# A change to a kernel

A Trainium2 kernel in raw Bass. Each change is traced through the code before it is run; then its result is given, and at the end why.

## The inputs

From the reference program:

~~~python
D_MODEL = 2048
BATCH = 1
SEQ = 256
DEPTH = 1
D_HGRN = D_MODEL // 2
HGRN_HEAD_DIM = 128
HGRN_HEADS = D_HGRN // HGRN_HEAD_DIM
D_CONV = D_MODEL - D_HGRN
D_MIX = D_HGRN + D_CONV
CONV_WIDTH = 3
CHUNK = 64
D_FF = -(-8 * D_MODEL // (3 * 256)) * 256
EPS = 1e-6
SPLIT_SIZES = (D_HGRN, D_HGRN, D_HGRN, D_HGRN, D_HGRN, D_CONV, D_CONV, D_CONV)
D_IN_PROJ = sum(SPLIT_SIZES)
SPLIT_OFFSETS = [int(o) for o in np.cumsum(SPLIT_SIZES)[:-1]]
N_HEADS_MLA = 8
Q_LORA_RANK = 512
KV_LORA_RANK = 512
QK_NOPE_DIM = 128
QK_ROPE_DIM = 64
QK_HEAD_DIM = QK_NOPE_DIM + QK_ROPE_DIM
V_HEAD_DIM = 128
MLA_WIDTH = N_HEADS_MLA * V_HEAD_DIM
N_HEADS_SB = 8
SB_HEAD_DIM = 128
SB_WIDTH = N_HEADS_SB * SB_HEAD_DIM
D_FF_2 = -(-8 * D_MODEL // (3 * 256)) * 256
D_IN = Q_LORA_RANK + KV_LORA_RANK + QK_ROPE_DIM + 3 * SB_WIDTH + 2 * D_MODEL
Q_BLOCK = 128
ROPE_THETA = 10000.0
_drawn_inputs = setup_inputs
def setup_inputs(seed=0):
    out = dict(first_inputs(seed))
    for name, value in second_inputs(seed + 1).items():
        if name != "x":
            out[name + "_2"] = value
    return out
def setup_inputs(seed=0):
    import zlib
    import numpy as np
    out = dict(_drawn_inputs(seed))
    spreads = {}
    factors = {'hgrn_norm_w': 6.934,
     'ffn_norm_w': 4.356,
     'final_norm_w': 2.677,
     'g_norm1_2': 7.138,
     'g_norm2_2': 4.209,
     'g_q_latent_2': 8.0,
     'g_kv_latent_2': 8.0,
     'g_q_head_2': 8.0,
     'g_k_head_2': 8.0}
    for name, (base, spread) in spreads.items():
        noise = np.random.default_rng([zlib.crc32(name.encode()), seed]).standard_normal(out[name].shape)
        drawn = base * np.exp(spread * noise) if base else spread * noise
        out[name] = __import__('jax').numpy.asarray(drawn.astype(out[name].dtype))
    for name, factor in factors.items():
        out[name] = (out[name] * factor).astype(out[name].dtype)
    return out
~~~

## The kernel

This version passes the check below. Parts that the changes do not touch are left out, as marked.

~~~python
from contextlib import ExitStack
import numpy as np
import concourse.bass as bass
from concourse import mybir
F32 = mybir.dt.float32
F32R = mybir.dt.float32r
U8 = mybir.dt.uint8
ALU = mybir.AluOpType
ACT = mybir.ActivationFunctionType
AX_X = mybir.AxisListType.X
ds = bass.ds
P = 128
S = 256
TT = S // P
D = 2048
KT = D // P
NB = 512
CK = 2
RING = 4
ADA_RING = 2
EPS = 1e-6
# ... lines 22 to 25 left out
GH_HEADS = 2
GROUPS = HEADS // GH_HEADS
GW = GH_HEADS * P
LEVELS = 7
NOPE, ROPE, VD = 128, 64, 128
QH = NOPE + ROPE
LAT = 512
C_PE, C_SB, C_GA = 2 * LAT, 2 * LAT + ROPE, 2 * LAT + ROPE + 3 * DH
# ... lines 34 to 51 left out
def shape_constants():
# ... lines 53 to 55 left out
    before = (r < t).astype(np.float32)
# ... lines 57 to 63 left out
    half = ROPE // 2
# ... lines 65 to 72 left out
        self.eng, self.sem, self.n, self.shift = eng, sem, 0, 0
    def done(self, ins):
        ins.then_inc(self.sem, 1)
        self.n += 1
        self.eng.wait_ge(self.sem, self.n + self.shift)
    def enter(self, i, first, per):
        self.shift, self.start, self.per = (i - first) * per, self.n, per
# ... lines 80 to 82 left out
def build_program(nc, a, out):
    V, A, T = nc.vector, nc.scalar, nc.tensor
    with ExitStack() as ctx:
        def sb(name, shape, dt=F32, stack=ctx):
            return stack.enter_context(nc.sbuf_tensor(name, shape, dt))
        def sem(name):
            return ctx.enter_context(nc.semaphore(name))
# ... lines 90 to 93 left out
        op_hi = sb("op_hi", [P, KT, S], F32R)
        op_lo = sb("op_lo", [P, KT, S], F32R)
# ... lines 96 to 112 left out
        small = sb("small", [P, 6, 32])
        mod = sb("mod", [P, KT])
        ident = plain[:, 0:P]
        after = plain[:, P:2 * P]
        ones = plain[:, 2 * P:3 * P]
        sbmask = plain[:, 3 * P:6 * P]
        parts = sb("parts", [P, 2, TT, 4])
# ... lines 120 to 127 left out
                sb(f"ya_gap{j}", [P, (56 + j) * P], stack=use)
                ya_lo.append(sb(f"ya_lo{j}", [P, HEADS // 2, S], F32R, stack=use))
        with ExitStack() as use:
# ... lines 131 to 138 stand in the diff
            shared = sb("shared", [P, S], stack=use)
        with ExitStack() as use:
            proj = sb("proj", [P, TT, 8256], stack=use)
        xw = proj[:, :, 6144:6144 + D]
# ... lines 143 to 146 left out
        with ExitStack() as use:
            xn = sb("xn", [P, TT, D], stack=use)
            stage = sb("stage", [P, 2, CK, S], stack=use)
            with ExitStack() as inner:
                wrow = sb("wrow", [P, D], stack=inner)
# ... lines 152 to 174 left out
        with ExitStack() as use:
# ... lines 176 to 179 left out
            f_hi = sb("f_hi", [P, 2, CK, S], F32R, stack=use)
            f_lo = sb("f_lo", [P, 2, CK, S], F32R, stack=use)
        with ExitStack() as use:
            with ExitStack() as inner:
                lat_hi = sb("lat_hi", [P, 8, S], F32R, stack=inner)
                lat_lo = sb("lat_lo", [P, 8, S], F32R, stack=inner)
            with ExitStack() as inner:
                m_q = sb("m_q", [P, TT, GH_HEADS, QH], stack=inner)
                m_k = sb("m_k", [P, TT, GH_HEADS, NOPE], stack=inner)
# ... lines 189 to 195 stand in the diff
                s_l = sb("s_l", [P, GH_HEADS, TRI], stack=inner)
                s_n = sb("s_n", [P, GH_HEADS, TRI], stack=inner)
            sb("under_xn", [P, TT * D], stack=use)
            with ExitStack() as inner:
                m_const = sb("m_const", [P, TRI + ROPE // 2], stack=inner)
                m_pos = sb("m_pos", [P, TT], mybir.dt.int32, stack=inner)
# ... lines 202 to 212 left out
        with ExitStack() as use:
            acc = use.enter_context(nc.psum_tensor("acc", [P, 2, TT, NB], F32))
            tp = use.enter_context(nc.psum_tensor("tp", [P, 2, NB], F32))
            aux = use.enter_context(nc.psum_tensor("aux", [P, 2, NB], F32))
# ... lines 217 to 220 left out
        s_const = sem("const_loaded")
        s_piece = [sem(f"x_piece{j}") for j in range(4)]
        s_ident, s_gain = sem("ident_loaded"), sem("gain_loaded")
        raw_ready = [sem(f"raw_ready{k}") for k in range(RING)]
        hi_ready, lo_ready = sem("hi_ready"), sem("lo_ready")
        chunk_used = sem("chunk_used")
        acc_free = [sem("acc_free0"), sem("acc_free1")]
        ada_ready = [sem(f"ada_ready{k}") for k in range(ADA_RING)]
        ada_used, ada_summed, ada_col, ada_kept = sem("ada_used"), sem("ada_summed"), sem("ada_col"), sem("ada_kept")
        s_act, s_dve = sem("act_step"), sem("dve_step")
        s_setup = sem("setup")
        sq_done, var_ready, root_ready, norm_ready = sem("squares_done"), sem("variance_ready"), sem("root_ready"), sem("norm_ready")
        tp_ready, stage_ready, op_ready = sem("transposed"), sem("stage_ready"), sem("operand_ready")
# ... lines 234 to 240 stand in the diff
        w_ada = chunks(a["w_ada_2"][0])
        CH, BL = {}, {}
        c = b = 0
        for name, nc_, nb_ in (("in1", 32, 4), ("in1b", 96, 0), ("out1", 32, 4), ("gu1", 176, 22), ("dn1", 88, 4),
                               ("in2", 25, 4), ("up", 14, 7), ("in2b", 40, 5),
                               ("in2c", 64, 8), ("pp", 32, 8), ("out2", 32, 4), ("gu2", 176, 22), ("dn2", 88, 4)):
# ... lines 247 to 249 left out
        OG = {}
# ... lines 251 to 254 left out
        def sp_chunk(sp, c, i, per, src, n=NB):
            if c >= RING or later(i):
                sp.wait_ge(lo_ready, i * per + c - RING + 1)
            sp.dma_start(raw[:, c % RING, :, 0:n], src).then_inc(raw_ready[c % RING], 16)
        def act_chunk(act, c, i, per, n=NB):
            k = c % RING
            act.wait_ge(raw_ready[k], i * (per // RING * 16) + 16 * (c // RING) + 16)
            if c >= RING or later(i):
                act.wait_ge(chunk_used, i * per + c - RING + 1)
            A.activation(hi[:, k, :, 0:n], raw[:, k, :, 0:n], ACT.Copy).then_inc(hi_ready, 1)
        def dve_chunk(dve, c, i, per, n=NB):
            k = c % RING
# ... lines 267 to 282 stand in the diff
                pe.wait_ge(acc_free[b % 2], i * (per // 2) + b // 2)
        def turns(eng, n, body):
# ... lines 285 to 288 left out
        def sp_pairs(sp, name, n, src, also=None):
# ... lines 290 to 306 left out
        def split_pairs(eng, chunk, name, n, readout, parts=8, at=None, feed=None):
# ... lines 308 to 323 left out
        def block_done(eng, name, i, m, parts=8):
            eng.wait_ge(chunk_used, i * (2 * parts) + CH[name] + parts * (m + 1))
        def norm_squares_only(act, n, t, src=None, into=None):
# ... lines 327 to 342 left out
        HALF = D // 2
        def part_squares(act, src, kind, t, j, c, junk, n):
            A.activation(junk[:, 0:c.stop - c.start], src[:, t, c], ACT.Square, accum_out=parts[:, kind, t, j:j + 1]).then_inc(part_done, 1)
            act.wait_ge(part_done, n)
        def root_table(act):
            A.activation(small[:, 4, 31:32], cols[:, 0:1], ACT.Sqrt)
        def act_norm_root(act, n, w):
            act.wait_ge(var_ready, n)
            A.activation(small[:, 3, 0:w], small[:, 2, 0:w], ACT.Sqrt).then_inc(root_ready, 1)
        def dve_norm_root(dve, cd, n, w):
            v, r, y, tmp = (small[:, j, 0:w] for j in (1, 2, 3, 4))
# ... lines 354 to 368 stand in the diff
                if G >= 2:
                    pe.wait_ge(stage_ready, CK * (G - 1))
                for kk in range(CK):
                    for t in range(TT):
                        col = (CK * g + kk) * P
# ... lines 374 to 376 left out
        def act_operand(act, g0, n, scale, bias=None, only=None):
            for g in range(n) if only is None else only:
                G = g0 + g
                act.wait_ge(tp_ready, G + 1)
                if G >= 2:
                    act.wait_ge(op_ready, G - 1)
                for kk in range(CK):
# ... lines 384 to 389 stand in the diff
                dve.wait_ge(stage_ready, CK * (G + 1))
                cd.done(V.tensor_copy(op_hi[:, kt:kt + CK], stage[:, G % 2]))
                V.tensor_tensor(op_lo[:, kt:kt + CK], stage[:, G % 2], op_hi[:, kt:kt + CK].bitcast(F32),
                                ALU.subtract).then_inc(op_ready, 1)
        def pe_fed(pe, op, n, src):
            pe_operand(pe, OG[op], n, src, only=range(min(2, n)))
            def feed(k):
                if 0 < k and k + 1 < n:
                    pe_operand(pe, OG[op], n, src, only=[k + 1])
# ... lines 399 to 420 stand in the diff
            def feed(k):
                if 0 < k < 7:
                    operand(k + 1)
                if k < 8:
                    pe.wait_ge(op_ready, OG[op] + k + 1)
            return feed
        def act_fed(act, op, n, scale, bias=None):
            return lambda k: act_operand(act, OG[op], n, scale, bias, only=[k]) if k < n else None
        def dve_fed(dve, cd, op, n):
            return lambda k: dve_operand(dve, cd, OG[op], n, 0, only=[k]) if k < n else None
# ... lines 431 to 457 left out
        def pe_ada(pe, n, i):
# ... lines 459 to 461 left out
            for f in range(4):
                mm = T.matmul(aux[:, 1, f:f + 1], ada_acc[:, f * P:(f + 1) * P], ones[:, 0:1], start=True, stop=True)
# ... lines 464 to 468 left out
        def dve_ada_at(dve, cd, n, ring, before=True):
# ... lines 470 to 475 left out
        def pe_ada_at(pe, n, before=True):
# ... lines 477 to 484 left out
        REC = (((4 * DH, ACT.Silu), (DH + NB, ACT.Copy), (2 * DH + NB, ACT.Copy)),
# ... lines 486 to 970 left out
        LEFT = (((op2_hi, op2_lo), 0), ((op2_hi, op2_lo), 2)) + tuple(((op_hi, op_lo), kt) for kt in (0, 2, 4, 6, 12, 14))
# ... lines 972 to 1100 left out
        AHEAD = 3
        def act_ahead(act, name, ks):
            for k in ks:
                act_chunk(act, CH[name] + k, 0, 16)
        def dve_ahead(dve, name, ks):
            for k in ks:
                dve_chunk(dve, CH[name] + k, 0, 16)
# ... lines 1108 to 1156 left out
        def dve_gu(dve, cd, n, feed, roots=None, begun=None):
            name, f = f"gu{n}", ff[n]
            product = lambda i: dve_product(dve, n, i, roots)
            ada_at = dve_ada_at(dve, cd, A_GU1 if n == 1 else A_GU2, ada_ring2, before=False)
            def pair(i, with_ada):
                if with_ada and not isinstance(i, int):
                    cd.enter(i, 1, 8)
                for m in range(2):
                    for k in range(8):
                        if m == 0 and not later(i):
                            feed(k)
                        if n == 1 or later(i) or m or k >= AHEAD:
                            dve_chunk(dve, CH[name] + 8 * m + k, i, 16)
                        if begun and not later(i) and m == 0 and k == 0:
                            begun()
                        if roots and not later(i) and m == 1 and k == 0:
                            norm_steps(dve, cd, roots)
                            for t in range(TT):
                                dve.sem_inc(norm_ready)
                        if m == 0 and k == 1 and later(i):
                            product(i - 1)
                        if with_ada:
                            ada_at(i, 8 * m + k)
                        elif n == 2 and isinstance(i, int) and 8 * m + k == 2:
                            dve_ada_keep(dve, ADA - 1, 0)
                if with_ada and not isinstance(i, int):
                    cd.leave(10 if n == 1 else 3)
            gu_turns(dve, n, pair)
# ... lines 1185 to 1195 left out
        def pe_gu(pe, n, feed):
            name = f"gu{n}"
            def at(with_ada):
                def f(i, k):
                    if with_ada:
                        pe_ada_at(pe, A_GU1 if n == 1 else A_GU2, before=False)(i, k)
                    elif n == 2 and isinstance(i, int) and k == 1:
                        pe_ada(pe, ADA - 1, 0)
                    if k == 3 and later(i):
                        pe_turn(pe, n, i - 1)
                return f
            gu_turns(pe, n, lambda i, with_ada: pe_pair(pe, name, i, at(with_ada), feed=feed))
            if n == 1:
                pe_ada(pe, A_DN1 - 1, 0)
        STEPS = 44
# ... lines 1211 to 1221 left out
        def sp_dn(sp, n, w):
            for j in range(STEPS):
# ... lines 1224 to 1228 left out
                q, kc = dn_at(j)
                for m in range(2):
                    c0 = (2 * q + m) * NB
# ... lines 1232 to 1235 left out
        def act_dn(act, n):
            f, c0 = ff[n], CH[f"dn{n}"]
            for j in range(STEPS):
                q, kc = dn_at(j)
# ... lines 1240 to 1256 left out
        def dve_dn(dve, cd, n, lo_done, readout, roots=None):
            f, c0 = ff[n], CH[f"dn{n}"]
            for j in range(STEPS):
                q, kc = dn_at(j)
                dve.wait_ge(f["sp"], j + 1)
                V.tensor_tensor(f_lo[:, j % 2], hid[:, 2 * kc:2 * kc + 2, :], f_hi[:, j % 2].bitcast(F32), ALU.subtract).then_inc(lo_done, 1)
# ... lines 1263 to 1270 left out
                s = j - 2
                if n == 1 and s >= 0:
                    if s < DN1_ADA:
# ... lines 1274 to 1279 stand in the diff
                    dve.wait_ge(s_row, 16)
                    dve.wait_ge(x_added, 2)
# ... lines 1282 to 1288 stand in the diff
            dve.wait_ge(ada_kept, kept)
            cd.done(V.scalar_tensor_tensor(out=mod[:], in0=ada[:, base:base + KT], scalar=1.0, in1=cols[:, gain:gain + KT], op0=ALU.add, op1=ALU.mult))
        def pe_dn(pe, n, lo_done):
            f, c0, b = ff[n], CH[f"dn{n}"], BL[f"dn{n}"]
            for j in range(STEPS):
                q, kc = dn_at(j)
                pe.wait_ge(lo_done, j + 1)
# ... lines 1296 to 1302 stand in the diff
                if n == 1 and 0 <= s < DN1_ADA and s % 8 == 7:
# ... lines 1304 to 1352 stand in the diff
                part_squares(act, x, 0, t, 3, slice(3 * NB, D), xn[:, 1], 19 + t)
            act_norm_root(act, 4, TT)
        def dve_norm_second(dve, cd):
            dve.wait_ge(part_done, 12 + 8)
            ss, v = small[:, 0, 0:TT], small[:, 1, 0:TT]
# ... lines 1358 to 1364 stand in the diff
            return ring[:, c % RING].rearrange("p a (b n) -> p (a b) n", n=ROPE)
        C2 = CH["in2"]
        G_UP, G_SB, G_GATE, G_PP, G_OUT, G_END = (CH[n] - C2 for n in ("up", "in2b", "in2c", "pp", "out2", "gu2"))
        PE0 = C_KV + HEADS * (NOPE + VD)
        SB0 = PE0 + ROPE
# ... lines 1370 to 1376 left out
        def gate_cols(j):
            c0 = j * NB if j < 7 else FREE0 - ROPE
            return proj[:, :, c0:c0 + NB]
        def in2_src(G):
            if G < 2 * 8:
                b, k = G // 8, G % 8
                c0 = b * NB
            elif G < G_UP:
                b, k = 0, G - 17
                c0 = C_SB
            elif G < G_GATE:
                b, k = (G - G_SB) // 8, (G - G_SB) % 8
                c0 = C_SB + (b + 1) * NB
            else:
                b, k = (G - G_GATE) // 8, (G - G_GATE) % 8
                c0 = C_GA + b * NB
            return w_in2[k][:, :, c0:c0 + NB]
        def up_src(u):
            b, k = u // 2, u % 2
            c0 = (b if b < 3 else b - 3) * NB
# ... lines 1397 to 1403 left out
        def sp_second(sp):
            for G in range(G_END):
# ... lines 1406 to 1416 left out
                elif G < G_SB:
                    sp_chunk(sp, c, 0, 4, up_src(G - G_UP))
                elif G < G_OUT:
                    sp_chunk(sp, c, 0, 4, pp_src(G - G_PP))
                else:
# ... lines 1422 to 1428 stand in the diff
            return (B2 + n) % 2
        def freed2(n):
            return (B2 + n) // 2 + 1
# ... lines 1432 to 1440 left out
        sk = {n: sem("stick_" + n) for n in ("in", "tr", "q", "k", "z", "l", "n", "b", "tail", "w", "e", "a", "o", "op")}
        lt = {n: sem("latent_" + n) for n in ("sq", "var", "root", "ready", "tr", "ev", "split")}
        ml = {n: sem("mla_" + n) for n in ("sq", "sum", "var", "root", "in", "v", "tr", "rt", "qk", "kr", "z", "m", "e", "p", "ptr", "pt", "o", "op", "q", "kp")}
        yb_split = sem("stick_out_split")
# ... lines 1445 to 1469 left out
        def act_latent_squares(act, l):
            act.wait_ge(acc_free[bank2(l)], freed2(l))
            for t in range(TT):
                A.activation(xn[:, t, l * LAT:(l + 1) * LAT], proj[:, t, l * LAT:(l + 1) * LAT], ACT.Square,
                             accum_out=small[:, 0, 2 * l + t:2 * l + t + 1]).then_inc(lt["sq"], 1)
# ... lines 1475 to 1555 left out
        def act_second(act):
            h2 = lambda g: act_operand(act, OG["h2"], 8, lambda m: mod[:, m:m + 1], lambda m: ada[:, m:m + 1], only=[g])
            merged = lambda g: act_operand(act, OG["merged"], 8, None, only=[g])
            for G in range(G_END):
# ... lines 1560 to 1599 left out
                if G == G_SB + 2:
# ... lines 1601 to 1603 left out
                    A.activation(small[:, 3, 0:32], small[:, 2, 0:32], ACT.Sqrt).then_inc(ml["root"], 1)
# ... lines 1605 to 1616 left out
                if G == G_OUT + 26:
                    root_table(act)
                for b in range(3):
                    if G == G_OUT + 8 * b + 11:
                        act.wait_ge(added, b + 1)
                        for t in range(TT):
                            part_squares(act, x, 0, t, b, slice(b * NB, (b + 1) * NB), xn[:, 1], 13 + 2 * b + t)
        def dve_angles(dve, cd, part):
            r, n, tmp = m_ang[:, 2], m_ang[:, 3], m_ang[:, 0]
            if part == 0:
                dve.wait_ge(m_load, 2 * 16)
                cd.done(V.tensor_copy(small[:, 4, 0:TT], m_pos[:]))
                for t in range(TT):
                    cd.done(V.tensor_scalar(r[:, t], m_const[:, TRI:], small[:, 4, t:t + 1], None, ALU.mult))
                cd.done(V.tensor_scalar(n, r, float(0.5 / np.pi), 12582912.0, ALU.mult, ALU.add))
# ... lines 1632 to 1656 left out
        def dve_rope_products(cd, v, heads, tables, js):
            av, bv = rope_halves(v)
            tmp = rope_scratch(heads)
# ... lines 1660 to 1662 left out
        def dve_rope_sums(cd, v, heads):
            av, bv = rope_halves(v)
            tmp = rope_scratch(heads)
            cd.done(V.tensor_tensor(av, tmp[:, 0], tmp[:, 1], ALU.subtract))
            return V.tensor_tensor(bv, tmp[:, 2], tmp[:, 3], ALU.add)
# ... lines 1668 to 1674 stand in the diff
                                               in1=heads_of(m_const[:, 0:TRI]), op0=ALU.mult, op1=ALU.add))
                for t, seg in SEGS:
                    cd.done(V.tensor_reduce(m_st[:, 0, :, t], m_s[:, :, seg], AX_X, ALU.max))
                V.tensor_scalar(m_st[:, 1], m_st[:, 0], -1.0, None, ALU.mult).then_inc(ml["m"], 1)
            if at == 6:
                dve.wait_ge(ml["e"], g * 4 + 4)
                cd.done(V.reciprocal(m_st[:, 0], m_st[:, 2]))
                for t, seg in SEGS:
                    n = seg.stop - seg.start
                    V.tensor_tensor(m_s[:, :, seg], m_s[:, :, seg], m_st[:, 0, :, t:t + 1].to_broadcast([P, GH_HEADS, n]), ALU.mult).then_inc(ml["p"], 1)
            if at == 10:
# ... lines 1686 to 1688 left out
                V.tensor_tensor(l, aux[:, :, 0:S], h.bitcast(F32), ALU.subtract).then_inc(ml["op"], 1)
        def dve_stick(dve, cd, g, at):
# ... lines 1691 to 1693 left out
            if at == 8:
# ... lines 1695 to 1698 left out
                V.scalar_tensor_tensor(out=s_b[:], in0=z, scalar=0.0, in1=s_l[:], op0=ALU.min, op1=ALU.subtract).then_inc(sk["b"], 1)
            if at == 11:
                dve.wait_ge(sk["b"], g + 1)
                dve.wait_ge(sk["tail"], g + 1)
                V.tensor_tensor(s_b[:], s_b[:], tp[:, :, 0:TRI], ALU.subtract).then_inc(sk["w"], 1)
            if at == 12:
                dve.wait_ge(sk["e"], g + 1)
# ... lines 1706 to 1714 stand in the diff
                    t = G - 9
                    V.tensor_scalar(x[:, t], xw2[:, t], small[:, 3, TT + t:TT + t + 1], None, ALU.mult).then_inc(x1_ready, 1)
                if G == 11:
# ... lines 1718 to 1754 left out
                if G == G_SB + 2:
# ... lines 1756 to 1758 left out
                    for t in range(TT):
                        ss = small[:, 0, 16 + 8 * t:24 + 8 * t]
# ... lines 1761 to 1776 left out
                if n is not None and 24 <= n < 32:
                    done2(dve, n)
                    j, half = (n - 24) // 2, (n - 24) % 2
                    mine, p = gate_cols(j + 4 * half), bank2(n)
                    dve.wait_ge(acc_free[bank2(23)], freed2(23))
                    V.tensor_tensor(mine, mine, acc[:, p], ALU.mult).then_inc(acc_free[p], 1)
                    if half:
                        dve.wait_ge(acc_free[p], freed2(n))
                        dve.wait_ge(acc_free[bank2(n - 1)], freed2(n - 1))
                        V.tensor_tensor(gate_cols(j), gate_cols(j), mine, ALU.add).then_inc(gated, 1)
# ... lines 1787 to 1789 left out
                if G_OUT + 1 <= G < G_OUT + 5:
                    merged(4 + G - (G_OUT + 1))
                if G == G_OUT + 14:
# ... lines 1793 to 1799 stand in the diff
            if j < 2:
                pe.wait_ge(stage_ready, CK * (OG["h2"] + 8))
            else:
                pe.wait_ge(lt["ev"], CK * (j - 1))
            for kk in range(CK):
# ... lines 1805 to 1813 left out
        def pe_mla(pe, g, at):
# ... lines 1815 to 1832 left out
            if at == 2:
                pe.wait_ge(ml["qk"], 2 * g + 2)
                pe.wait_ge(ml["kr"], g + 1)
                for h in range(GH_HEADS):
                    for t, seg in SEGS:
                        dst = aux[:, h, seg]
# ... lines 1839 to 1854 left out
        def pe_stick(pe, g, at):
# ... lines 1856 to 1866 left out
            if at == 5:
# ... lines 1868 to 1873 left out
                for h in range(GH_HEADS):
                    q, kk = s_qk[:, h, 0:S], s_qk[:, h, S:2 * S]
# ... lines 1876 to 1899 left out
        def pe_key_product(pe, c, b):
            pe.wait_ge(lo_ready, c + 1)
            wh, wl = all_tiles(hi, c), all_tiles(lo, c)
            dst = acc[0:ROPE, b % 2, 0, 0:S]
            for kt in range(KT):
                T.matmul(dst, wh[:, kt], op_hi[:, kt], start=kt == 0, stop=False)
                T.matmul(dst, wl[:, kt], op_hi[:, kt], start=False, stop=False)
                mm = T.matmul(dst, wh[:, kt], op_lo[:, kt], start=False, stop=kt == KT - 1)
            mm.then_inc(chunk_used, 1)
        def pe_second(pe, h2):
            n = 0
            for G in range(G_END):
                c, into = C2 + G, acc[:, bank2(n)]
# ... lines 1913 to 1921 left out
                elif G < G_SB:
                    k = (G - G_UP) % 2
                    kt = CK * k + (0 if G - G_UP < 6 else 4)
                    pe.wait_ge(lt["split"], kt // 2 + 1)
# ... lines 1926 to 1929 left out
                elif G < G_OUT:
                    k = (G - G_PP) % 4
                    if (G - G_PP) % 8 < 4:
                        pe.wait_ge(ml["op"], GROUPS)
                        pe_chunk(pe, c, 0, 4, into, CK * (k % 2), k == 0, k == 3, left=(ya_hi[k // 2], ya_lo[k // 2]))
                    else:
                        pe.wait_ge(yb_split, k + 1)
                        pe_chunk(pe, c, 0, 4, into, HEADS + CK * k, k == 0, k == 3)
                else:
# ... lines 1939 to 1945 stand in the diff
                    pe_latent(pe, G - 16)
                if G == 21:
                    pe_key_rope(pe)
# ... lines 1949 to 1983 left out
        def _(act):
# ... lines 1985 to 1989 left out
            def ffn1_feed(k):
                if k == 4:
                    wait_free(act, "out1")
# ... lines 1993 to 2003 stand in the diff
        def _(dve):
            cd = Count(dve, s_dve)
            dve_start(dve)
            dve_in1(dve, cd)
            dve_rec(dve, cd)
# ... lines 2009 to 2030 stand in the diff
                        dve.sem_inc(acc_free[p])
                        dve.wait_ge(added, q0 + j + TT)
                        return
                    V.tensor_tensor(gt_tmp[:], acc[:, p], gt_row[:, c].unsqueeze(1).to_broadcast([P, TT, NB]), ALU.mult).then_inc(acc_free[p], 1)
                    dve.wait_ge(acc_free[p], (BL[name] + j) // 2 + 1)
                    V.tensor_tensor(x[:, :, c], x[:, :, c], gt_tmp[:], ALU.add).then_inc(added, 1)
# ... lines 2037 to 2045 stand in the diff
            pe_start(pe)
            pe_in1(pe)
# ... lines 2048 to 2050 left out
            def ffn1_feed(k):
                if k < 7:
                    b = BL["out1"] + (k + 1) // 2
                    pe.wait_ge(acc_free[b % 2], b // 2 + 1)
# ... lines 2055 to 2062 stand in the diff
            pool.wait_ge(chunk_used, CH["dn1"] + 8)
            pool.dma_start(wrow[:], a["final_norm_w"].unsqueeze(0).to_broadcast([P, D])).then_inc(s_row, 16)
            pool.wait_ge(op_ready, OG["h2"] + 8)
# ... lines 2066 to 2068 left out
            pool.dma_start(m_gq[:], a["g_q_head_2"][:, NOPE:QH].to_broadcast([P, ROPE])).then_inc(m_gain, 16)
            pool.dma_start(m_gk[:], a["g_k_head_2"][:, NOPE:QH].to_broadcast([P, ROPE])).then_inc(m_gain, 16)
# ... lines 2071 to 2083 left out
~~~

## The check

Each version is built for the chip and then run in the instruction-level simulator with its race detector on. The run must end, and the outputs must be finite and agree with the reference within bounds. A version can fail by a data race, a semaphore race, a deadlock, NaN or inf, wrong values, a read of memory that it has not written, or a refusal by the build. The simulator fills memory that was never written with NaN and refuses most reads of bytes that still belong to an earlier tile.

## Change 1, to the kernel above

~~~diff
--- before.py
+++ after.py
@@ -131,8 +131,7 @@
             sb("ring0_gap", [P, 8256 + 6144], stack=use)
             ada_ring0 = sb("ada_ring0", [P, ADA_RING, CK, NB], stack=use)
         with ExitStack() as use:
-            turned = sb("turned", [P, TT, P], stack=use)
-            sb("xw_gap", [P, 2 * 1024 - TT * P], stack=use)
+            sb("xw_gap", [P, 2 * 1024], stack=use)
             xw2 = sb("xw2", [P, TT, D], stack=use)
         with ExitStack() as use:
             sb("shared_gap", [P, 60 * P], stack=use)
@@ -189,7 +188,7 @@
                 m_kp = sb("m_kp", [P, TT, GH_HEADS, ROPE], stack=inner)
                 m_v = sb("m_v", [P, TT, GH_HEADS, VD], stack=inner)
                 m_qk = sb("m_qk", [P, GH_HEADS, 2 * S], stack=inner)
-                m_rt = sb("m_rt", [ROPE, GH_HEADS, 2 * S], stack=inner)
+                m_rt = sb("m_rt", [P, GH_HEADS, 2 * S], stack=inner)
             with ExitStack() as inner:
                 s_in = sb("s_in", [P, TT, 3, GW], stack=inner)
                 s_qk = sb("s_qk", [P, GH_HEADS, 2 * S], stack=inner)
@@ -234,7 +233,8 @@
         s_out = sem("out_stored")
         s_row = sem("row_loaded")
         x_added, xw_ready, part_done = sem("x_block_added"), sem("weighted"), sem("part_squares")
-        norm_diag, norm_scaled = sem("norm_diagonal"), sem("norm_scaled_half")
+        first_tile = sem("first_tile_done")
+        norm_scaled = sem("norm_scaled_piece")
         def chunks(w):
             return w.rearrange("(c k p) n -> c p k n", p=P, k=CK)
         w_in, w_out, w_gu, w_dn = (chunks(a[n][0]) for n in ("w_in", "w_out", "w_gate_up", "w_down"))
@@ -267,16 +267,18 @@
             dve.wait_ge(hi_ready, i * per + c + 1)
             V.tensor_tensor(lo[:, k, :, 0:n], raw[:, k, :, 0:n], hi[:, k, :, 0:n].bitcast(F32),
                             ALU.subtract).then_inc(lo_ready, 1)
-        def pe_chunk(pe, c, i, per, into, kt, first, last, n=NB, left=(op_hi, op_lo)):
+        def pe_chunk(pe, c, i, per, into, kt, first, last, n=NB, left=(op_hi, op_lo), half=None):
             k = c % RING
             pe.wait_ge(lo_ready, i * per + c + 1)
-            for kk in range(CK):
-                for t in range(TT):
+            for t in range(TT):
+                for kk in range(CK):
                     lh, ll = (o[:, kt + kk, t * P:(t + 1) * P] for o in left)
                     dst = into[:, t, 0:n]
                     T.matmul(dst, lh, hi[:, k, kk, 0:n], start=first and kk == 0, stop=False)
                     T.matmul(dst, lh, lo[:, k, kk, 0:n], start=False, stop=False)
                     mm = T.matmul(dst, ll, hi[:, k, kk, 0:n], start=False, stop=last and kk == CK - 1)
+                if t == 0 and half is not None:
+                    mm.then_inc(half, 1)
             mm.then_inc(chunk_used, 1)
         def pe_acc_wait(pe, b, i, per):
             if b >= 2 or later(i):
@@ -354,15 +356,24 @@
             V.reciprocal(r, v).then_inc(var_ready, 1)
             dve.wait_ge(root_ready, n)
             cd.done(V.tensor_tensor(tmp, y, y, ALU.mult))
-            cd.done(V.tensor_tensor(tmp, tmp, v, ALU.mult))
-            cd.done(V.tensor_scalar(tmp, tmp, -0.5, 1.5, ALU.mult, ALU.add))
-            cd.done(V.tensor_tensor(y, y, tmp, ALU.mult))
-        def dve_norm_spread(dve, src):
-            for t in range(TT):
-                ins = V.tensor_scalar(turned[:, t], ident, small[:, 3, t:t + 1], None, ALU.mult)
-            ins.then_inc(norm_diag, 1)
-            for t in range(TT):
-                V.tensor_scalar(xn[:, t, HALF:], src[:, t, HALF:], small[:, 3, t:t + 1], None, ALU.mult).then_inc(norm_scaled, 1)
+            cd.done(V.scalar_tensor_tensor(out=tmp, in0=v, scalar=-0.5, in1=tmp, op0=ALU.mult, op1=ALU.mult))
+            cd.done(V.scalar_tensor_tensor(out=y, in0=tmp, scalar=1.5, in1=y, op0=ALU.add, op1=ALU.mult))
+        SPREAD = (0, CK * P, 2 * CK * P, 4 * CK * P, D)
+        def spread_of(g):
+            return max(j for j in range(4) if SPREAD[j] <= g * CK * P)
+        def dve_norm_spread(dve, src, js):
+            for j in js:
+                c = slice(SPREAD[j], SPREAD[j + 1])
+                for t in range(TT):
+                    V.tensor_scalar(xn[:, t, c], src[:, t, c], small[:, 3, t:t + 1], None, ALU.mult).then_inc(norm_scaled, 1)
+        def dve_second_steps(dve, name, src):
+            def after(g):
+                if g == 0:
+                    dve_norm_spread(dve, src, [2])
+                    dve_chunk(dve, CH[name] + 2, 0, 16)
+                if g == 1:
+                    dve_norm_spread(dve, src, [3])
+            return after
         def pe_operand(pe, g0, n, src, only=None):
             for g in range(n) if only is None else only:
                 G = g0 + g
@@ -384,6 +395,12 @@
                     m = CK * g + kk
                     A.activation(stage[:, G % 2, kk], tp[:, G % 2, kk * S:(kk + 1) * S], ACT.Identity,
                                  scale=scale(m) if scale else 1.0, bias=bias(m) if bias else 0.0).then_inc(stage_ready, 1)
+        def dve_operand_by_tile(dve, cd, G, kt):
+            for kk in range(CK):
+                dve.wait_ge(stage_ready, CK * G + kk + 1)
+                cd.done(V.tensor_copy(op_hi[:, kt + kk], stage[:, G % 2, kk]))
+                ins = V.tensor_tensor(op_lo[:, kt + kk], stage[:, G % 2, kk], op_hi[:, kt + kk].bitcast(F32), ALU.subtract)
+            ins.then_inc(op_ready, 1)
         def dve_operand(dve, cd, g0, n, kt0, only=None):
             for g in range(n) if only is None else only:
                 G, kt = g0 + g, kt0 + CK * g
@@ -399,22 +416,16 @@
                 if k < n:
                     pe.wait_ge(op_ready, OG[op] + k + 1)
             return feed
-        def pe_normed(pe, op, src, n):
+        def pe_normed(pe, op, n):
             def operand(g):
                 G = OG[op] + g
                 pe.wait_ge(stage_ready, CK * (G - 1))
-                if g < 4:
-                    pe.wait_ge(norm_diag, n)
-                else:
-                    pe.wait_ge(norm_scaled, TT * n)
+                pe.wait_ge(norm_scaled, TT * (4 * (n - 1) + spread_of(g) + 1))
                 for kk in range(CK):
                     for t in range(TT):
                         c = (CK * g + kk) * P
                         dst = tp[:, G % 2, kk * S + t * P:kk * S + (t + 1) * P]
-                        if g < 4:
-                            ins = T.matmul(dst, src[:, t, c:c + P], turned[:, t], start=True, stop=True)
-                        else:
-                            ins = T.transpose(dst, xn[:, t, c:c + P], ident)
+                        ins = T.transpose(dst, xn[:, t, c:c + P], ident)
                 ins.then_inc(tp_ready, 1)
             operand(0)
             operand(1)
@@ -1274,6 +1285,8 @@
                         dve_ada(dve, cd, A_DN1 + s // 8, 0, s % 8, ada_ring2)
                     if s >= 8 and s % 8 == 1:
                         dve_ada_keep(dve, A_DN1 + s // 8 - 1, 0)
+                if n == 1 and j == 23:
+                    dve_eps_row(cd)
                 if n == 1 and j == 24:
                     dve_modulation(dve, cd, 16, C_GN1, 8)
                 if n == 1 and j == 37:
@@ -1282,7 +1295,8 @@
                     dve.wait_ge(chunk_used, c0 + 2 * 34)
                     for t in range(TT):
                         V.tensor_tensor(xw2[:, t, 0:HALF], x[:, t, 0:HALF], wrow[:, 0:HALF], ALU.mult).then_inc(xw_ready, 1)
-            dve_ahead(dve, "in2" if n == 1 else "end", range(2 if n == 1 else 0))
+            if n == 1:
+                dve_ahead(dve, "in2", range(1))
             readout(1, 0)
             readout(1, 1)
         def dve_modulation(dve, cd, base, gain, kept):
@@ -1296,7 +1310,8 @@
                 for m in range(2):
                     if kc == 0:
                         pe_acc_wait(pe, b + 2 * q + m, 0, 2)
-                    pe_chunk(pe, c0 + 2 * j + m, 0, 4, acc[:, (b + m) % 2], 0, kc == 0, kc == 21, left=(f_hi[:, j % 2], f_lo[:, j % 2]))
+                    pe_chunk(pe, c0 + 2 * j + m, 0, 4, acc[:, (b + m) % 2], 0, kc == 0, kc == 21, left=(f_hi[:, j % 2], f_lo[:, j % 2]),
+                             half=first_tile if j == STEPS - 1 else None)
                 if j == 0:
                     pe_turn(pe, n, 10)
                 s = j - 2
@@ -1304,49 +1319,58 @@
                     pe_ada(pe, A_DN1 + s // 8, 0)
         def dn_done(dve, name, q, m):
             dve.wait_ge(chunk_used, CH[name] + 44 * q + 43 + m)
+        EPS_ROW = small[:, 5, 12:16]
+        def dve_eps_row(cd):
+            cd.done(V.memset(EPS_ROW[:, 0:TT], EPS * EPS))
+            cd.done(V.memset(EPS_ROW[:, TT:2 * TT], EPS))
         def readout_dn1(dve):
             def f(q, m):
-                dn_done(dve, "dn1", q, m)
                 j = 2 * q + m
                 c = slice(j * NB, (j + 1) * NB)
                 p = (BL["dn1"] + m) % 2
-                if j < 3:
+                if j < 2:
+                    dn_done(dve, "dn1", q, m)
                     V.tensor_tensor(x[:, :, c], x[:, :, c], acc[:, p], ALU.add).then_inc(x_added, 1)
                     dve.wait_ge(x_added, j + 1)
                     dve.sem_inc(acc_free[p])
-                    if j == 2:
-                        V.tensor_tensor(xw2[:, :, c], x[:, :, c], wrow[:, c].unsqueeze(1).to_broadcast([P, TT, NB]), ALU.mult).then_inc(xw_ready, 1)
                     return
                 for t in range(TT):
+                    if t == 0:
+                        dve.wait_ge(first_tile, m + 1)
+                    else:
+                        dn_done(dve, "dn1", q, m)
                     V.tensor_tensor(x[:, t, c], x[:, t, c], acc[:, p, t], ALU.add).then_inc(x_added, 1)
-                    dve.wait_ge(x_added, 4 + t)
+                    dve.wait_ge(x_added, 2 * j - 1 + t)
                     V.tensor_tensor(xw2[:, t, c], x[:, t, c], wrow[:, c], ALU.mult).then_inc(xw_ready, 1)
                 dve.sem_inc(acc_free[p])
             return f
         def act_norm_first(act):
             c2, c3 = slice(2 * NB, 3 * NB), slice(3 * NB, D)
             junk = xn[:, 0]
-            act.wait_ge(x_added, 3)
             for t in range(TT):
-                part_squares(act, x, 0, t, 1, c2, junk, 5 + t)
-            act.wait_ge(xw_ready, TT + 1)
-            for t in range(TT):
-                part_squares(act, xw2, 1, t, 1, c2, junk, 7 + t)
-            for t in range(TT):
-                act.wait_ge(x_added, 4 + t)
-                part_squares(act, x, 0, t, 2, c3, junk, 9 + 2 * t)
-                act.wait_ge(xw_ready, TT + 2 + t)
-                part_squares(act, xw2, 1, t, 2, c3, junk, 10 + 2 * t)
+                act.wait_ge(x_added, 3 + t)
+                part_squares(act, x, 0, t, 1, c2, junk, 5 + 2 * t)
+                act.wait_ge(xw_ready, 3 + t)
+                part_squares(act, xw2, 1, t, 1, c2, junk, 6 + 2 * t)
+            act.wait_ge(x_added, 5)
+            part_squares(act, x, 0, 0, 2, c3, junk, 9)
+            act.wait_ge(xw_ready, 5)
+            part_squares(act, xw2, 1, 0, 2, c3, junk, 10)
+            act.wait_ge(x_added, 6)
+            part_squares(act, x, 0, 1, 2, c3, junk, 11)
             act_norm_root(act, 3, 4)
         def dve_norm_first(dve, cd):
+            dve.wait_ge(xw_ready, 6)
+            w = xw2[:, 1, 3 * NB:]
+            V.scalar_tensor_tensor(out=xn[:, 1, 0:NB], in0=w, scalar=1.0, in1=w, op0=ALU.mult, op1=ALU.mult,
+                                   accum_out=parts[:, 1, 1, 2:3]).then_inc(part_done, 1)
             dve.wait_ge(part_done, 12)
-            ss, v, tmp = small[:, 0, 0:4], small[:, 1], small[:, 4, 0:TT]
-            cd.done(V.tensor_reduce(ss, parts[:, :, :, 0:3].rearrange("p k t j -> p (k t) j"), AX_X, ALU.add))
-            cd.done(V.tensor_scalar(v[:, TT:4], ss[:, 0:TT], 1.0 / D, EPS, ALU.mult, ALU.add))
-            cd.done(V.tensor_scalar(tmp, ss[:, TT:4], 1.0 / D, None, ALU.mult))
-            cd.done(V.scalar_tensor_tensor(out=v[:, 0:TT], in0=v[:, TT:4], scalar=EPS, in1=tmp, op0=ALU.mult, op1=ALU.add))
+            ss, w, v = small[:, 0], small[:, 0, 0:4], small[:, 1, 0:4]
+            cd.done(V.tensor_reduce(ss[:, 2:6], parts[:, :, :, 0:3].rearrange("p k t j -> p (k t) j"), AX_X, ALU.add))
+            cd.done(V.scalar_tensor_tensor(out=ss[:, 0:2], in0=ss[:, 2:4], scalar=EPS, in1=ss[:, 4:6], op0=ALU.mult, op1=ALU.add))
+            cd.done(V.scalar_tensor_tensor(out=v, in0=w, scalar=1.0 / D, in1=EPS_ROW, op0=ALU.mult, op1=ALU.add))
             dve_norm_root(dve, cd, 3, 4)
-            dve_norm_spread(dve, xw2)
+            dve_norm_spread(dve, xw2, (0, 1))
         def act_norm_second(act):
             for t in range(TT):
                 act.wait_ge(added, 4 + t)
@@ -1358,7 +1382,7 @@
             cd.done(V.tensor_reduce(ss, parts[:, 0], AX_X, ALU.add))
             cd.done(V.tensor_scalar(v, ss, 1.0 / D, EPS, ALU.mult, ALU.add))
             dve_norm_root(dve, cd, 4, TT)
-            dve_norm_spread(dve, x)
+            dve_norm_spread(dve, x, (0, 1))
         w_in2, w_out2, w_gu2, w_dn2 = (chunks(a[n][0]) for n in ("w_in_2", "w_out_2", "w_ffn_in_2", "w_ffn_out_2"))
         w_uq, w_ukv, w_pa, w_pb = (chunks(a[n][0]) for n in ("w_uq_2", "w_ukv_2", "w_proj_mla_2", "w_proj_sb_2"))
         def all_tiles(ring, c):
@@ -1422,7 +1446,7 @@
                     sp_chunk(sp, c, 0, 4, out2_src(G - G_OUT))
                 if G - 8 in ADA_AT and G < G_UP:
                     if ADA_AT[G - 8] == 0:
-                        sp.wait_ge(xw_ready, TT + 3)
+                        sp.wait_ge(xw_ready, TT + 4)
                     sp_ada(sp, A_IN2, 0, ADA_AT[G - 8], ada_ring3)
         B2 = BL["in2"]
         def bank2(n):
@@ -1668,7 +1692,9 @@
         def dve_mla(dve, cd, g, at):
             if at == 3:
                 dve.wait_ge(ml["rt"], g + 1)
-                V.tensor_copy(m_rt[:], aux[0:ROPE]).then_inc(ml["kr"], 1)
+                if g == 0:
+                    cd.done(V.memset(m_rt[ROPE:P], 0.0))
+                V.tensor_copy(m_rt[0:ROPE], aux[0:ROPE]).then_inc(ml["kr"], 1)
             if at == 5:
                 dve.wait_ge(ml["z"], g + 1)
                 cd.done(V.scalar_tensor_tensor(out=m_s[:], in0=aux[:, :, 0:TRI], scalar=float(QH) ** -0.5,
@@ -1706,9 +1732,13 @@
                 V.tensor_tensor(s_b[:], s_b[:], heads_of(sbmask), ALU.mult).then_inc(sk["a"], 1)
         def dve_second(dve, cd, out_readout):
             merged = lambda g: dve_operand(dve, cd, OG["merged"], 8, 0, only=[g])
+            after = dve_second_steps(dve, "in2", xw2)
             for G in range(G_END):
-                if G < 8:
+                if G == 0:
+                    dve_operand_by_tile(dve, cd, OG["h2"], 0)
+                elif G < 8:
                     dve_operand(dve, cd, OG["h2"], 8, 0, only=[G])
+                after(G)
                 if G >= AHEAD:
                     dve_chunk(dve, C2 + G, 0, 4)
                 if G in (9, 10):
@@ -1793,7 +1823,7 @@
                     dve_modulation(dve, cd, 64, C_GN2, 20)
                 if n is not None and 32 <= n:
                     out_readout((n - 32) // 2, n % 2)
-            dve_ahead(dve, "gu2", range(2))
+            dve_ahead(dve, "gu2", range(1))
             out_readout(1, 1)
         def pe_latent(pe, j):
             pe.wait_ge(lt["ready"], 2 * (j // 2) + 2)
@@ -1939,7 +1969,7 @@
                     k = (G - G_OUT) % 8
                     if G < G_OUT + 8:
                         pe.wait_ge(op_ready, OG["merged"] + k + 1)
-                    pe_chunk(pe, c, 0, 4, into, CK * k, k == 0, k == 7)
+                    pe_chunk(pe, c, 0, 4, into, CK * k, k == 0, k == 7, half=first_tile if G == G_END - 1 else None)
                 if G in ENDS:
                     n += 1
                 if 16 <= G < 16 + LG:
@@ -1993,11 +2023,13 @@
                 feed(k)
             act_gu(act, 1, ffn1_feed, 1)
             act_dn(act, 1)
-            act_ahead(act, "in2", range(AHEAD))
+            act_ahead(act, "in2", range(2))
             act_norm_first(act)
+            act_ahead(act, "in2", range(2, AHEAD))
             act_second(act)
-            act_ahead(act, "gu2", range(AHEAD))
+            act_ahead(act, "gu2", range(2))
             act_norm_second(act)
+            act_ahead(act, "gu2", range(2, AHEAD))
             act_gu(act, 2, act_fed(act, "ffn2", 8, lambda m: mod[:, m:m + 1], lambda m: ada[:, 48 + m:49 + m]))
             act_dn(act, 2)
         @block.vector
@@ -2009,22 +2041,25 @@
             last = dve_out1(dve, cd)
             dve_gu(dve, cd, 1, dve_fed(dve, cd, "ffn1", 8), 1, last)
             dve_dn(dve, cd, 1, dn_lo[1], readout_dn1(dve), 1)
-            dve_ahead(dve, "in2", range(2, AHEAD))
             dve_norm_first(dve, cd)
+            dve_ahead(dve, "in2", range(1, 2))
             def readout2(name, q0):
                 def f(i, m):
                     j = 2 * i + m
                     p = (BL[name] + m) % 2
-                    if name == "out2":
-                        block_done(dve, name, i, m)
-                    else:
-                        dn_done(dve, name, i, m)
+                    whole = lambda: block_done(dve, name, i, m) if name == "out2" else dn_done(dve, name, i, m)
                     if name == "out2":
                         dve.wait_ge(x1_ready, TT)
                     dve.wait_ge(row_in, 16 if name == "out2" else 32)
                     c = slice(j * NB, (j + 1) * NB)
+                    if j < 3:
+                        whole()
                     if j == 3:
                         for t in range(TT):
+                            if t == 0:
+                                dve.wait_ge(first_tile, 3 if name == "out2" else 5)
+                            else:
+                                whole()
                             V.tensor_tensor(gt_tmp[:, t], acc[:, p, t], gt_row[:, c], ALU.mult).then_inc(tail, 1)
                             dve.wait_ge(tail, (0 if name == "out2" else TT) + t + 1)
                             V.tensor_tensor(x[:, t, c], x[:, t, c], gt_tmp[:, t], ALU.add).then_inc(added, 1)
@@ -2037,9 +2072,16 @@
                     dve.wait_ge(added, q0 + j + 1)
                 return f
             dve_second(dve, cd, readout2("out2", 0))
-            dve_ahead(dve, "gu2", range(2, AHEAD))
             dve_norm_second(dve, cd)
-            dve_gu(dve, cd, 2, dve_fed(dve, cd, "ffn2", 8))
+            dve_ahead(dve, "gu2", range(1, 2))
+            after = dve_second_steps(dve, "gu2", x)
+            def ffn2_feed(k):
+                if k == 0:
+                    dve_operand_by_tile(dve, cd, OG["ffn2"], 0)
+                elif k < 8:
+                    dve_operand(dve, cd, OG["ffn2"], 8, 0, only=[k])
+                after(k)
+            dve_gu(dve, cd, 2, ffn2_feed)
             dve_dn(dve, cd, 2, dn_lo[2], readout2("dn2", 5))
         @block.tensor
         def _(pe):
@@ -2055,8 +2097,8 @@
                 ffn1[0](k)
             pe_gu(pe, 1, ffn1_feed)
             pe_dn(pe, 1, dn_lo[1])
-            pe_second(pe, pe_normed(pe, "h2", xw2, 1))
-            pe_gu(pe, 2, pe_normed(pe, "ffn2", x, 2))
+            pe_second(pe, pe_normed(pe, "h2", 1))
+            pe_gu(pe, 2, pe_normed(pe, "ffn2", 2))
             pe_dn(pe, 2, dn_lo[2])
         @block.gpsimd
         def _(pool):
~~~

### Trace

1. Hunks in order.
   - `turned` is removed and its 256 floats are folded into `xw_gap`.
   - `m_rt` grows from 64 to 128 partitions.
   - `norm_diag` goes; `first_tile` is new.
   - `pe_chunk` puts `t` outside `kk` and takes `half`.
   - `dve_norm_root` fuses two ops. `SPREAD` cuts the scaling of `xn` into four pieces counted on `norm_scaled`.
   - `dve_operand_by_tile` is new; `pe_normed` now always transposes `xn`.
   - `dve_dn` adds `dve_eps_row` and readies one chunk ahead; `pe_dn` passes `half`.
   - `readout_dn1`, `act_norm_first` and `dve_norm_first` change the counts of `x_added`, `xw_ready` and `part_done`.
   - The `sp_ada` wait becomes `TT + 4`. `dve_mla` clears rows 64 to 127 of `m_rt`.
   - `dve_second`, the act and vector blocks and `readout2` move chunks 1 and 2 and read tile 0 early.

2. Layout. The old `turned` plus gap was 256 + 1792 = 2048 floats and the new gap is 2048, so `xw2` keeps its address. `m_rt` keeps 1024 floats per partition. After `m_q` 768, `m_k` 512, `m_kp` 256, `m_v` 512 and `m_qk` 1024, it lies at 3072 to 4096 of its stack. `s_l` and `s_n` lie at 2560 to 4096, so the stick phase overwrites it, and the clear runs only for `g == 0`. Is a stick group between MLA groups? The lines that schedule the groups are left out. The two inner stacks are disjoint in lifetime as written, and stick needs the `in2b` columns. No fault can be shown. The clear itself follows `dve.wait_ge(ml["rt"], g + 1)`, behind PE's reads of `lat_lo`; MATMULs complete in program order, as the Trainium skill's TensorE page says.

3. `pe_chunk`. With `t` outer, each `dst = into[:, t, 0:n]` is one 2 KiB bank of `acc` (512 fp32). `start=first and kk == 0` opens each bank at its own first matmul. Does an early read of tile 0 collide with tile 1? They are different banks, so no. `first_tile` counts: dn1 gives 1 and 2, the last out2 chunk gives 3, dn2 gives 4 and 5. The waits are `m + 1`, then 3, then 5; all agree.

4. `norm_scaled`. Pieces start at 0, 256, 512, 1024. `spread_of(g)` gives 0, 1, 2, 2, 3, 3, 3, 3. For n=1 the waits are 2, 4, 6, 6, 8; for n=2 they are 10, 12, 14, 14, 16. Each piece adds two, in order (0, 1), 2, 3. Can PE starve? `operand(0)` and `operand(1)` need only 4 (or 12), given by `dve_norm_spread(..., (0, 1))`. DVE then serves operand 0 and issues piece 2 without any wait. Operand 4 is asked for at `feed(3)`, after DVE issued piece 3 at G = 1. No cycle.

5. Chunks. DVE does in2 chunk 0 in `dve_dn`, chunk 1 after the norm, chunk 2 in `after(0)`, and `G >= AHEAD` takes the rest. For gu2 the same three are done, and `dve_gu` skips k below 3 on the peeled trip. ACT does 0 and 1, then the norm, then 2; `act_norm_root` waits for `var_ready`, which DVE raises with no need of chunk 1 or 2. Order of `lo_ready` is kept. `cd` steps in the feed fall on the peeled trip, outside the counted loop.

6. `dve_operand_by_tile` waits for `CK * G + kk + 1`, matching one `stage_ready` per `kk`. Only the second subtract carries `op_ready`; is the first one's write covered? VectorE is strict FIFO, and the `cd.done` copy between them is itself waited for, so the increment comes after it.

7. Arithmetic. `ss[:, 2:6]` holds x sums at 2, 3 and xw sums at 4, 5. Then `ss[:, 0:2]` = EPS·x + xw, and dividing by D and adding (EPS², EPS) gives the old `v`. `EPS_ROW` is written at j = 23, before use; other users of `small[:, 5]` are in lines left out. The Newton step (−0.5·v·y² + 1.5)·y is the old one.

8. `x_added` gives 1, 2 for j < 2, then 3, 4, then 5, 6; `2 * j - 1 + t` gives 3, 4, 5, 6. `xw_ready` is 2 from the half, then 3 to 6; `TT + 4` is 6. ACT's waits of 3 + t, 5 and 6 each name the right tile.

9. `part_done` now has two incrementing engines. ACT's `part_squares` ends in `then_inc(part_done, 1)` and `act.wait_ge(part_done, n)`. In `act_norm_first` the numbers run 5 to 8, then 9, 10 and 11. DVE's new `scalar_tensor_tensor(..., accum_out=parts[:, 1, 1, 2:3]).then_inc(part_done, 1)` is meant as the twelfth. Does anything put DVE's increment after ACT's eleventh? Its only wait before it is `dve.wait_ge(xw_ready, 6)`, which DVE itself satisfies. `dve.wait_ge(part_done, 12)` stands after the increment.

10. Run it. DVE adds x tile 1 of block 3, `x_added` = 6, then multiplies into `xw2`, `xw_ready` = 6, then squares and increments. ACT, released at `x_added` 6, may still be at square 9 or 10, or be running 11. With ten ACT increments done and DVE's landing first, `part_done` is 11 while ACT's eleventh is in flight. `act.wait_ge(part_done, 11)` then passes on DVE's increment. If ACT lags further, even the wait for 9 can be met by DVE's. So one wait has two possible sets of satisfying increments.

11. Does the ambiguity damage data? DVE's wait for 12 needs all twelve, and ACT's next step waits for `var_ready`, so `parts` is complete before use. The junk regions differ: ACT uses `xn[:, 0]`, DVE `xn[:, 1, 0:NB]`. Values would be right, yet the wait remains unordered with the increment, which is a semaphore race in its own right.

12. The second norm: squares 13 to 20 come from ACT alone and `part_squares(..., 19 + t)` ends at 20 = 12 + 8. No mixing there. `xn` written in full is read by PE transposes before `act_latent_squares`, which waits for `acc_free` of block 0, after those transposes; ordered.

13. Weighing: counts, banks, slots and arithmetic agree. The one place where no line gives order is `part_done`, incremented by DVE while ACT waits for 9, 10 or 11. It exists in the wait graph on every schedule, though the values stay right. The forecast is a semaphore race in the first norm of the second block, with a pass possible if the detector accepts waits whose outcome is harmless.

Verdict before the run: it fails with a semaphore race (chance of passing: 27 in 100).

### Result

The version failed with a semaphore race.

~~~text
SemaphoreRace: DVE (I-6936) increments semaphore 136:part_squares from 11 to 12 and is not ordered after Activation (I-3360)'s wait for it >= 5, which can be met by Activation (I-3358) (incremented it to 5) and also by this update: on hardware the wait may pass after either.
~~~

## Trying a fix

Steps 9 and 10 found it: DVE's I-6936 is the square into `parts[:, 1, 1, 2:3]`; it raises `part_squares` unordered against Activation's waits, first I-3360's for 5. Counting that square on `s_dve` and raising `part_done` only after eleven keeps both the overlap and later counts.

~~~diff
--- before.py
+++ after.py
@@ -1363,7 +1363,8 @@
             dve.wait_ge(xw_ready, 6)
             w = xw2[:, 1, 3 * NB:]
-            V.scalar_tensor_tensor(out=xn[:, 1, 0:NB], in0=w, scalar=1.0, in1=w, op0=ALU.mult, op1=ALU.mult,
-                                   accum_out=parts[:, 1, 1, 2:3]).then_inc(part_done, 1)
-            dve.wait_ge(part_done, 12)
+            cd.done(V.scalar_tensor_tensor(out=xn[:, 1, 0:NB], in0=w, scalar=1.0, in1=w, op0=ALU.mult, op1=ALU.mult,
+                                           accum_out=parts[:, 1, 1, 2:3]))
+            dve.wait_ge(part_done, 11)
+            dve.sem_inc(part_done)
             ss, w, v = small[:, 0], small[:, 0, 0:4], small[:, 1, 0:4]
             cd.done(V.tensor_reduce(ss[:, 2:6], parts[:, :, :, 0:3].rearrange("p k t j -> p (k t) j"), AX_X, ALU.add))
~~~

DVE's increment to 12 now follows the eleven increments that Activation's waits count, so none of those waits can pass on it. `cd.done` covers DVE's own square, and the later counts 13 to 20 stay. The added `s_dve` step lies outside counted loops. The remaining risk is a second fault, such as the unseen users of `small[:, 5]` or of the bytes under `xn[:, 1]` and `m_rt`; a pass is more likely. Chance of passing: 77 in 100.

The patched version passed the check.

The pass confirms that DVE's increment now follows the eleven that ACT's waits count; it was not run on a chip. This cures the fault. DVE's square can still run beside ACT's, so nothing of the change is given up; one `s_dve` step and one `sem_inc` are added. `dve_norm_second` needs no mending, since ACT alone makes its increments. The other hunks were not tested alone.

## Why change 1 failed

The rule behind the message: a wait must not be satisfiable by another increment that is ordered neither after the wait nor after the increments that it counted. Before the change ACT made the increments 5 to 12 itself, so each came after its own earlier waits, and `dve.wait_ge(part_done, 12)` only read the count. The printed code suggests that only the checker objects: the root waits for `var_ready`, which DVE raises only after its wait for all twelve. No chip run was made.

The trace in hindsight. The forecast was right, by the right cause. Steps 9 and 10 decided it: two engines increment `part_done`, and DVE's guard is filled by DVE itself. Step 13 is false in "while ACT waits for 9, 10 or 11": the exposed waits in `act_norm_first` are 5 to 11, seven of them, and the message names the wait for 5. Nothing printed holds DVE back until ACT has reached square 9. Step 11's view that values stay right agrees with the printed waits. The patched version, which keeps the other hunks, passes in the simulator with the bank reads, `norm_scaled` and the early first tile in place. Step 2 on group scheduling and step 7 on other users of `small[:, 5]` rested on left-out lines.

To carry over. When one of a series of increments moves to another engine, check every intermediate wait on that semaphore, from the first in the series: the moved increment must come after the wait or after the increments that the wait counts. A correct final total does not give that order.
